# A change to a kernel

A Trainium2 kernel in raw Bass. Each change is traced through the code before it is run; then its result is given, and at the end why.

## The inputs

From the reference program:

~~~python
D_MODEL = 1024
BATCH = 1
SEQ = 256
DEPTH = 2
GRID_W = 64
CTX_LEN = 256
N_MIXERS = 2
N_ATTN_LAYERS = (DEPTH + 1) // 2
N_HGRN_LAYERS = DEPTH // 2
EPS = 1e-6
HEAD_DIM = 64
N_HEADS = D_MODEL // HEAD_DIM
N_KV_HEADS = 4
GROUP = N_HEADS // N_KV_HEADS
WINDOW = 128
BLOCK = 128
ROPE_THETA = 10000.0
ATTN_IN_W = (N_HEADS + 2 * N_KV_HEADS) * HEAD_DIM
HG_EXPAND = 128
HG_HEADS = D_MODEL // HG_EXPAND
HG_DK = HG_EXPAND
HG_DV = D_MODEL // HG_HEADS
HG_DF = HG_HEADS * HG_DK
HG_CHUNK = 32
HG_SPLITS = [HG_DF, 2 * HG_DF, 3 * HG_DF, 3 * HG_DF + D_MODEL]
HG_IN_W = 3 * HG_DF + 2 * D_MODEL
D_FF = 2816
CONV_W = 3
SWA_HEADS = 8
SWA_KV_HEADS = 2
SWA_HEAD_DIM = 64
SWA_WINDOW = 128
SWA_BLOCK = 128
GLA_HEADS = 4
GLA_DK = D_MODEL // 2 // GLA_HEADS
GLA_DV = D_MODEL // GLA_HEADS
GLA_GATE_RANK = 16
GLA_TAU = 16.0
GLA_CHUNK = 64
SWA_Q_W = SWA_HEADS * SWA_HEAD_DIM
SWA_KV_W = SWA_KV_HEADS * SWA_HEAD_DIM
GLA_K_W = GLA_HEADS * GLA_DK
GLA_V_W = GLA_HEADS * GLA_DV
def setup_inputs(seed=0):
    out = dict(first_inputs(seed))
    for name, value in second_inputs(seed + 1).items():
        if name != "x":
            out[name + "_2"] = value
    return out
def setup_inputs(seed=0):
    import zlib
    import numpy as np
    out = dict(_drawn_inputs(seed))
    spreads = {}
    factors = {'norm1_g': 3.311,
     'attn_q_gain': 8.0,
     'attn_k_gain': 8.0,
     'attn_sink': 8.0,
     'hgrn_o_gain': 4.027,
     'hgrn_lb_logits': 4.58,
     'ffn_conv_b': 7.127,
     'ffn1_norm_2': 4.309,
     'mix_norm_2': 3.1,
     'swa_q_norm_2': 8.0,
     'swa_k_norm_2': 8.0,
     'swa_sinks_2': 58.551,
     'gla_gate_bias_2': 3.032,
     'gla_out_norm_2': 6.448,
     'ffn2_norm_2': 5.189}
    for name, (base, spread) in spreads.items():
        noise = np.random.default_rng([zlib.crc32(name.encode()), seed]).standard_normal(out[name].shape)
        drawn = base * np.exp(spread * noise) if base else spread * noise
        out[name] = __import__('jax').numpy.asarray(drawn.astype(out[name].dtype))
    for name, factor in factors.items():
        out[name] = (out[name] * factor).astype(out[name].dtype)
    return out
~~~

## The kernel

This version passes the check below. Parts that the changes do not touch are left out, as marked.

~~~python
import math
from contextlib import ExitStack
import numpy as np
import concourse.bass as bass
from concourse import mybir
F32 = mybir.dt.float32
F32R = mybir.dt.float32r
ALU = mybir.AluOpType
ACT = mybir.ActivationFunctionType
AX_X = mybir.AxisListType.X
P = 128
D = 1024
KD = D // P
T = 256
TT = T // P
FF = 2816
KF = FF // P
HALF = KF // 2
EPS = 1e-6
HD = 64
NEG = -1.0e30
SCALE = HD ** -0.5
LEVELS = [1, 2, 4, 8, 16, 32, 64]
NL = len(LEVELS) + 1
HG_HEADS = 8
GLA_HEADS = 4
GLA_TAU = 16.0
GLA_RANK = 16
X, C = 0, 1
RAW, RING = 4, 4
SLAB = HALF * P
AHEAD = RING
ADA_FIRST, ADA_QKV, ADA_ATT = 8, 24, 16
VEC = {}
# ... lines 35 to 43 left out
VEC_W = _at
CON = {}
# ... lines 46 to 53 left out
CON_W = _at
CON_EARLY = CON["both"][0]
PAIRS = [(j, 4 + j) for j in range(4)] + [(8 + j, 12 + j) for j in range(4)]
SWA_PAIRS = [(j, 4 + j) for j in range(4)]
def plan():
    slabs, panels, start, ada = [], [], {}, []
    def add_ada(count):
        for n in range(len(ada), len(ada) + count):
            ada.append(len(panels))
            panels.append((f"ada{n // 24}", 2 * (n % 24), 2, None, D))
# ... lines 64 to 76 left out
    def ffn(phase, up, down):
        add(phase, up, 0, 2 * KF, D)
        add(phase + "_down", down, 0, 2 * KD, SLAB)
# ... lines 80 to 103 left out
    def tiles(w):
        k, n = w.shape
        return w.reshape(k // P, P, n // P, P).transpose(2, 1, 0, 3).reshape(n // P, P, k)
    def token_major(w):
        n = w.shape[1]
        return w.reshape(2, 4, P, n // 256, 256).transpose(3, 0, 2, 1, 4).reshape(2 * (n // 256), P, D)
    def down(w):
        return w.reshape(2, HALF, P, KD, P).transpose(3, 0, 2, 1, 4).reshape(2 * KD, P, SLAB)
    def pairs(first, second):
        return np.stack([first, second], 1).reshape(-1, P, first.shape[-1])
    def cat(*parts):
        return np.ascontiguousarray(np.concatenate(parts, 0))
# ... lines 116 to 138 left out
        qa, ka, va, qb, kb, vb, rb, lr, ga, gb = (w[:, i:j] for i, j in zip(cut[:-1], cut[1:]))
# ... lines 140 to 154 left out
    def put(name, value):
        at, width = VEC[name]
        vec[:value.shape[0], at:at + width] = value.reshape(value.shape[0], -1)
    def cols(v):
        return np.moveaxis(v.reshape(*v.shape[:-1], -1, P), -1, 0)
    def twice(v):
        return np.moveaxis(np.concatenate([v, v], -1), -1, 0)
    def rows(v):
        return np.broadcast_to(v.reshape(1, -1), (P, v.size))
# ... lines 164 to 190 left out
    def put(name, value):
        at, width = CON[name]
        con[:, at:at + width] = value.reshape(P, width)
# ... lines 194 to 221 left out
CONVS = {"ffn0_x": 0, "ffn0_c": 1, "ffn1": 2}
def tile_plan(start, n_slabs):
    freed, first, count = [], {}, {"v": 0, "a": 0}
    def add(phase, who):
        first.setdefault(phase, len(freed))
        for w in who:
            count[w] += 1
            freed.append((w, count[w]))
# ... lines 230 to 247 left out
def build(nc, dram, out):
    slabs, panels, start, ada = plan()
    freed, first_tile = tile_plan(start, len(slabs))
    with ExitStack() as ctx:
        scopes = [ctx]
        def sb(name, shape, dt=F32):
            return scopes[-1].enter_context(nc.sbuf_tensor(name, shape, dt))
        def sem(name):
            return ctx.enter_context(nc.semaphore(name))
        raw = [sb(f"raw{n}", [P, 2, SLAB]) for n in range(RAW)]
        w_hi = [sb(f"w_hi{n}", [P, SLAB], F32R) for n in range(RING)]
        w_lo = [sb(f"w_lo{n}", [P, SLAB], F32R) for n in range(RING)]
        res = [sb("res_x", [P, KD, T]), sb("res_c", [P, KD, T])]
        h_hi = sb("h_hi", [P, KD, T], F32R)
        h_lo = sb("h_lo", [P, KD, T], F32R)
        h_fp = sb("h_fp", [P, KD, T])
# ... lines 264 to 267 left out
        WIDE = ADA_QKV - 2
        c_wide = sb("c_wide", [P, KD, 2 * WIDE + 2])
        lb = sb("lb", [P, 4, KD])
# ... lines 271 to 275 left out
        gate = [sb(f"gate{n}", [P, T]) for n in range(2)]
        prod = [sb(f"prod{n}", [P, T]) for n in range(2)]
        def V(name, *shape):
            at, width = VEC[name]
            v = vec[:, at:at + width]
            return v if not shape else v.rearrange(shape[0], **shape[1])
        def K(name, cols=None):
            at, width = CON[name]
            return con[:, at:at + (cols or width)]
# ... lines 285 to 289 left out
        psum = [ctx.enter_context(nc.psum_tensor(f"bank{n}", [P, 512], F32)) for n in range(8)]
        NORM, ADA, SUMS, TURN = 4, 5, 6, 7
# ... lines 292 to 297 left out
        lo_ready = sem("lo_ready")
        slab_used = sem("slab_used")
        freed_v = sem("freed_v")
        freed_a = sem("freed_a")
# ... lines 302 to 322 left out
        def freed_by(o):
            who, n = freed[o]
            return (freed_v if who == "v" else freed_a), n
# ... lines 326 to 337 left out
        def split_hi(act, k, i=0):
            if k >= len(slabs):
                return
            p, place, width = slabs[k]
            if place == 0:
                act.wait_ge(raw_ready[p % RAW], 16 * (p // RAW + 1) + i * 16)
            if k >= RING:
                act.wait_ge(slab_used, k - RING + 1 + i * 8)
            act.activation(w_hi[k % RING][:, 0:width], raw[p % RAW][:, place, 0:width], ACT.Copy)\
                .then_inc(hi_ready, 1)
        def split_lo(dve, k, i=0):
            if k >= len(slabs):
                return
            p, place, width = slabs[k]
            dve.wait_ge(hi_ready, k + 1 + i * 8)
            dve.tensor_tensor(w_lo[k % RING][:, 0:width], raw[p % RAW][:, place, 0:width],
                              w_hi[k % RING][:, 0:width], ALU.subtract).then_inc(lo_ready, 1)
        def three(pe, out_ap, a_hi, a_lo, b_hi, b_lo, start, stop):
            pe.matmul(out_ap, a_hi, b_hi, start=start, stop=False)
            pe.matmul(out_ap, a_hi, b_lo, start=False, stop=False)
            return pe.matmul(out_ap, a_lo, b_hi, start=False, stop=stop)
        def multiply(pe, k, o, hi, lo, blocks=KD, first=True, last=True, k0=0, i=0, lap=4, norm=None):
            pe.wait_ge(lo_ready, k + 1 + i * lap)
            bank = psum[o % 4][:, 0:T]
            for b in range(blocks):
                w = slice(b * P, (b + 1) * P)
                if norm is not None:
                    pe.wait_ge(h_ready, KD * norm + b + 1)
                mm = three(pe, bank, w_hi[k % RING][:, w], w_lo[k % RING][:, w], hi[:, k0 + b, :], lo[:, k0 + b, :],
                           first and b == 0, last and b == blocks - 1)
            mm.then_inc(slab_used, 1)
        def bank_free(pe, o):
            if o >= 4:
                pe.wait_ge(*freed_by(o - 4))
        def multiply_tokens(pe, k, o, part, groups=4, width=256, norm=None):
            pe.wait_ge(lo_ready, k + 1)
            for t in range(TT):
                for b in range(groups):
# ... lines 376 to 384 left out
        ADA_PARTS = [(0, ADA_FIRST), (ADA_FIRST, ADA_QKV), (ADA_FIRST + ADA_QKV, ADA_ATT)]
        ADA_BANK = [psum[ADA], psum[ADA], psum[3]]
# ... lines 387 to 398 left out
        def ada_turn_pe(pe, part):
            rows = ADA_PARTS[part][1]
            pe.wait_ge(ada_rows, part + 1)
            for q in range(4):
                mm = pe.transpose(ADA_BANK[part][:, q * rows:(q + 1) * rows],
                                  conv[q // 2][0:rows, (q % 2) * P:(q % 2 + 1) * P], K("ident")[0:rows, 0:rows])
            mm.then_inc(ada_turned, 1)
# ... lines 406 to 427 left out
        def norm_act(act, n, t, base_freed, shift, s_before, mod_parts=None):
            act.wait_ge(eps_set, 1)
            act.activation(warm[:], eps[:], ACT.Sqrt)
            if n:
                act.wait_ge(h_ready, KD * n)
            for k in range(KD):
                if base_freed is None:
                    act.wait_ge((x_in, ctx_in)[t], 16)
                else:
                    act.wait_ge(*freed_by(base_freed + k))
                act.activation(h_fp[:, k, :], res[t][:, k, :], ACT.Square).then_inc(sq_ready, 1)
            act.wait_ge(norm_sum, n + 1)
            act.activation(rms[:], psum[NORM][:, 0:T], ACT.Sqrt, bias=eps[:], scale=1.0 / D).then_inc(rms_ready, 1)
            if s_before:
                act.wait_ge(slab_used, s_before)
            if mod_parts:
                act.wait_ge(mod_ready, mod_parts)
            for k in range(KD):
                act.wait_ge(h_fp_ready, KD * n + k + 1)
                if shift is None:
                    act.activation(h_hi[:, k, :], h_fp[:, k, :], ACT.Copy).then_inc(h_hi_ready, 1)
                else:
                    act.activation(h_hi[:, k, :], h_fp[:, k, :], ACT.Identity, bias=shift(k)).then_inc(h_hi_ready, 1)
        def norm_pe(pe, n):
            for k in range(KD):
                pe.wait_ge(sq_ready, KD * n + k + 1)
                mm = pe.matmul(psum[NORM][:, 0:T], K("ones"), h_fp[:, k, :], start=k == 0, stop=k == KD - 1)
            mm.then_inc(norm_sum, 1)
# ... lines 456 to 464 left out
        def norm_lo(dve, n, k, shift):
            dve.wait_ge(h_hi_ready, KD * n + k + 1)
            if shift is None:
                ins = dve.tensor_tensor(h_lo[:, k, :], h_fp[:, k, :], h_hi[:, k, :], ALU.subtract)
            else:
                ins = dve.scalar_tensor_tensor(h_lo[:, k, :], h_fp[:, k, :], shift(k), h_hi[:, k, :],
                                               ALU.add, ALU.subtract)
            ins.then_inc(h_ready, 1)
# ... lines 473 to 530 left out
        def ffn_up(eng, step, phase, n_ffn, conv_layer):
            with eng.Fori(0, 5) as i:
                for j in range(4):
                    step(eng, phase, n_ffn, conv_layer, j, i * 4 + j, i, i)
            for j in range(20, KF):
                step(eng, phase, n_ffn, conv_layer, j, j, None)
        def ffn_down_act(act, phase):
            for j in range(2 * KD):
                split_hi(act, start[phase + "_down"] + j + AHEAD)
        def residual_dve(dve, phase, t, gain, halves=1):
            s0, o0 = start[phase], first_tile[phase]
            for j in range(KD):
                dve.wait_ge(slab_used, s0 + halves * (j + 1))
                dve.scalar_tensor_tensor(res[t][:, j, :], psum[(o0 + j) % 4][:, 0:T], gain(j), res[t][:, j, :],
                                         ALU.mult, ALU.add).then_inc(freed_v, 1)
                for k in range(halves):
                    split_lo(dve, s0 + halves * j + k + AHEAD)
        def linear_pe(pe, phase, hi, lo, ready=None):
            s0, o0 = start[phase], first_tile[phase]
            for j in range(KD):
                bank_free(pe, o0 + j)
                if ready:
                    ready(j)
                multiply(pe, s0 + j, o0 + j, hi, lo)
        def region():
            scopes.append(ExitStack())
        def close():
            scopes.pop().close()
# ... lines 559 to 580 left out
        hg_v = sb("hg_v", [P, TT, D])
        hg_s = res[C][:].rearrange("p h (d v) -> p h d v", d=2)
        hg_sq = sb("hg_sq", [P, T])
        hg_root = sb("hg_root", [P, T])
        hg_o_hi = sb("hg_o_hi", [P, KD, T], F32R)
        hg_o_lo = sb("hg_o_lo", [P, KD, T], F32R)
        hg_sig = [[h_fp[:, 2 * d + n, :] for n in range(2)] for d in range(2)]
        hg_q = [sb(f"hg_q{n}", [P, T]) for n in range(2)]
        hg_g = [sb(f"hg_g{n}", [P, T]) for n in range(2)]
        hg_k = [[sb(f"hg_k{d}{n}", [P, T]) for n in range(2)] for d in range(2)]
        hg_p = [[sb(f"hg_p{d}{n}", [P, T]) for n in range(2)] for d in range(2)]
        hg_r = [sb(f"hg_r{d}", [P, T]) for d in range(2)]
        hg_u = [sb(f"hg_u{n}", [P, T]) for n in range(2)]
        hg_w = [sb(f"hg_w{n}", [P, T]) for n in range(2)]
        hg_a = [sb(f"hg_a{n}", [P, TT, P]) for n in range(2)]
        hg_kt = h_fp[:, 4:6, :].rearrange("p a (b q) -> p (a b) q", q=P)
# ... lines 597 to 645 left out
        ot_hi = sem("ot_hi")
        ot_ready = sem("ot_ready")
        sig_ready = sem("sig_ready")
        f_ready = sem("f_ready")
        decay_b = sem("decay_b")
        decay_f = sem("decay_f")
        kd_ready = sem("kd_ready")
        kd_ready_b = sem("kd_ready_b")
        kt_done = sem("kt_done")
        kt_ready = sem("kt_ready")
        state_done = sem("state_done")
        state_ready = sem("state_ready")
        uw_ready = sem("uw_ready")
        a_done = sem("a_done")
        a_ready = sem("a_ready")
        pv_done = sem("pv_done")
        lin_sq = sem("lin_sq")
# ... lines 663 to 676 left out
        r_set = sem("r_set")
# ... lines 678 to 683 left out
        def nsink_dve(dve, link):
            link(dve.tensor_scalar(nsink[:, 0:16], V("sink"), -1.0, None, ALU.mult))
            link(dve.tensor_scalar(nsink[:, 16:32], V("swa_sink"), -1.0, None, ALU.mult))
# ... lines 687 to 828 left out
        def turn_act(act, hi, tiles, n0):
            for f in range(tiles):
                act.wait_ge(ot_done, n0 + f + 1)
                act.activation(hi[:, f, :], psum[f % 2][:, 0:T], ACT.Copy).then_inc(ot_hi, 1)
        def turn_dve(dve, hi, lo, tiles, n0):
            for f in range(tiles):
                dve.wait_ge(ot_hi, n0 + f + 1)
                dve.tensor_tensor(lo[:, f, :], psum[f % 2][:, 0:T], hi[:, f, :], ALU.subtract).then_inc(ot_ready, 1)
        STEPS = [1, 2, 4, 8, 16, 32, 64, 128]
        NSTEP = len(STEPS)
        done = {"b": 0, "f": 0}
        def decay_step(eng, way, p, r, m, heads=False):
# ... lines 841 to 851 left out
        def decay_f_step(dve, p, r, m, heads=False):
            decay_step(dve, "f", p, r, m, heads)
        def decay_b_step(pool, p, r, m):
            decay_step(pool, "b", p, r, m)
        def values_pe(pe, phase, first_slab, groups, o, norm=None):
            s0 = start[phase] + first_slab
            for g in range(groups):
                bank_free(pe, o + 2 * g)
                bank_free(pe, o + 2 * g + 1)
                for part in range(2):
                    multiply_tokens(pe, s0 + 2 * g + part, o + 2 * g, part, norm=norm if g == 0 else None)
        def values_act(act, phase, first_slab, groups, o, dst):
            s0 = start[phase] + first_slab
            for g in range(groups):
                act.wait_ge(slab_used, s0 + 2 * g + 2)
                for t in range(TT):
                    act.activation(dst[:, t, g * 256:(g + 1) * 256], psum[(o + 2 * g + t) % 4][:, 0:256], ACT.Copy)\
                        .then_inc(freed_a, 1)
                for part in range(2):
                    split_hi(act, s0 + 2 * g + part + AHEAD)
        def hg_forget_act(act, s, o, n, d):
            act.wait_ge(slab_used, s + 1)
            if n >= 2:
                act.wait_ge(f_ready, n - 1)
            act.activation(hg_sig[d][n % 2], psum[o % 4][:, 0:T], ACT.Sigmoid).then_inc(freed_a, 1)
        def hgc_pe(pe):
            phase = "hg_c"
            s0, o0 = start[phase], first_tile[phase]
            values_pe(pe, phase, 0, 4, o0, norm=4)
            for h in range(HG_HEADS + 1):
                if h < HG_HEADS:
                    for d in range(2):
                        k = 8 + 2 * h + d
                        bank_free(pe, o0 + k)
                        multiply(pe, s0 + k, o0 + k, h_hi, h_lo)
                if h >= 1:
                    g = h - 1
                    pe.wait_ge(kd_ready, g + 1)
                    pe.wait_ge(kd_ready_b, g + 1)
                    if g:
                        pe.wait_ge(kt_ready, g)
                    for d in range(2):
                        for t in range(TT):
                            mm = pe.transpose(psum[TURN][:, (2 * d + t) * P:(2 * d + t + 1) * P],
                                              hg_r[d][:, t * P:(t + 1) * P], K("ident"))
                    mm.then_inc(kt_done, 1)
                    pe.wait_ge(kt_ready, g + 1)
                    if g:
                        pe.wait_ge(state_ready, g)
                    for d in range(2):
                        for t in range(TT):
                            mm = pe.matmul(psum[SUMS][:, d * P:(d + 1) * P], hg_kt[:, 2 * d + t, :],
                                           hg_v[:, t, g * P:(g + 1) * P], start=t == 0, stop=t == TT - 1)
                    mm.then_inc(state_done, 1)
        def hgc_act(act):
            phase = "hg_c"
            s0, o0 = start[phase], first_tile[phase]
            values_act(act, phase, 0, 4, o0, hg_v)
            for h in range(HG_HEADS + 1):
                if h < HG_HEADS:
                    for d in range(2):
                        k = 8 + 2 * h + d
                        hg_forget_act(act, s0 + k, o0 + k, h, d)
                        split_hi(act, s0 + k + AHEAD)
                if h >= 1:
                    g = h - 1
                    act.wait_ge(kt_done, g + 1)
                    if g:
                        act.wait_ge(state_done, g)
                    act.activation(hg_kt, psum[TURN][:].rearrange("p (b q) -> p b q", q=P), ACT.Copy)\
                        .then_inc(kt_ready, 1)
                    act.wait_ge(state_done, g + 1)
                    act.activation(hg_s[:, g, :, :], psum[SUMS][:, 0:2 * P].rearrange("p (d v) -> p d v", v=P), ACT.Copy)\
                        .then_inc(state_ready, 1)
        def hg_start_head(dve, link, h, n, o_f, o_b):
            if 2 <= n < HG_HEADS + 2:
                dve.wait_ge(kd_ready_b, min(n - 1, HG_HEADS))
            for d, o in ((0, o_f), (1, o_b)):
                dve.wait_ge(*freed_by(o))
                link(dve.tensor_scalar(hg_p[d][n % 2][:], hg_sig[d][n % 2], lb[:, 3, h:h + 1], lb[:, 2, h:h + 1],
                                       ALU.mult, ALU.add))
                ins = dve.tensor_scalar(hg_k[d][n % 2][:], hg_p[d][n % 2][:], -1.0, 1.0, ALU.mult, ALU.add)
            ins.then_inc(f_ready, 1)
        def hgc_dve(dve, link):
            phase = "hg_c"
            s0, o0 = start[phase], first_tile[phase]
            for k in range(8):
                split_lo(dve, s0 + k + AHEAD)
            for h in range(HG_HEADS):
                k = 8 + 2 * h
                hg_start_head(dve, link, h, h, o0 + k, o0 + k + 1)
                dve.wait_ge(f_ready, h + 1)
                if h:
                    dve.wait_ge(kt_done, h)
                link(dve.memset(hg_r[0][:], 1.0))
                for m in STEPS[:4]:
                    decay_f_step(dve, hg_p[0][h % 2][:], hg_r[0][:], m)
                split_lo(dve, s0 + k + AHEAD)
                for m in STEPS[4:]:
                    decay_f_step(dve, hg_p[0][h % 2][:], hg_r[0][:], m)
                dve.tensor_tensor(hg_r[0][:], hg_r[0][:], hg_k[0][h % 2][:], ALU.mult).then_inc(kd_ready, 1)
                split_lo(dve, s0 + k + 1 + AHEAD)
        def hgc_pool(pool):
            for h in range(HG_HEADS):
                pool.wait_ge(f_ready, h + 1)
                if h:
                    pool.wait_ge(kt_done, h)
                pool.memset(hg_r[1][:], 1.0).then_inc(r_set, 1)
                pool.wait_ge(r_set, h + 1)
                for m in STEPS:
                    decay_b_step(pool, hg_p[1][h % 2][:], hg_r[1][:], m)
                pool.tensor_tensor(hg_r[1][:], hg_r[1][:], hg_k[1][h % 2][:], ALU.mult).then_inc(kd_ready_b, 1)
        PARTS = [(0, 1), (2, 3), (4, 5, 6), (7, 8, 9)]
        LV = 9
        def hgx_unit_pe(pe, h, l):
            n = HG_HEADS + h
            q = hg_q[n % 2]
            if l < LV:
                a = LV * h + l
                pe.wait_ge(uw_ready, 10 * h + l + 1)
                if l >= 2 or h:
                    pe.wait_ge(a_ready, a - 1)
                for c in range(TT):
                    other = 1 - c if l == 8 else c
                    u = (q if l == 0 else hg_u[l % 2])[:, other * P:(other + 1) * P]
                    mm = pe.matmul(psum[4 + a % 2][:, c * P:(c + 1) * P], hg_w[l % 2][:, c * P:(c + 1) * P], u,
                                   start=True, stop=True)
                mm.then_inc(a_done, 1)
            if 1 <= l:
                a = LV * h + l - 1
                pe.wait_ge(a_ready, a + 1)
                if l == 1 and h:
                    pe.wait_ge(lin_norm, h)
                for c in range(TT):
                    to = 1 - c if l - 1 == 8 else c
                    mm = pe.matmul(psum[SUMS][:, to * P:(to + 1) * P], hg_v[:, c, h * P:(h + 1) * P],
                                   hg_a[a % 2][:, c, :], start=l == 1 and c == 0, stop=False, skip_group_check=True)
                mm.then_inc(pv_done, 1)
            if l == LV:
                pe.wait_ge(uw_ready, 10 * h + 10)
                for d in range(2):
                    mm = pe.matmul(psum[SUMS][:, 0:T], hg_s[:, h, d, :], hg_u[d][:], start=False, stop=d == 1,
                                   skip_group_check=True)
                mm.then_inc(pv_done, 1)
        def hgx_sum_pe(pe, h):
            pe.wait_ge(lin_sq, h + 1)
            if h:
                pe.wait_ge(lin_rms, h)
            pe.matmul(psum[TURN][:, 0:T], K("ones"), hg_sq[:], start=True, stop=True).then_inc(lin_sum, 1)
        def hgx_pe(pe):
            phase = "hg_x"
            s0, o0 = start[phase], first_tile[phase]
            values_pe(pe, phase, 0, 4, o0, norm=5)
            for h in range(HG_HEADS + 1):
                for part in range(4):
                    if h < HG_HEADS:
                        k = 8 + 4 * h + part
                        bank_free(pe, o0 + k)
                        multiply(pe, s0 + k, o0 + k, h_hi, h_lo)
                    if h >= 2 and part == 0:
                        hgx_sum_pe(pe, h - 2)
                    if h >= 1:
                        if h == 1 and part == 0:
                            pe.wait_ge(*freed_by(o0 + 7))
                            pe.wait_ge(state_ready, HG_HEADS)
                        for l in PARTS[part]:
                            hgx_unit_pe(pe, h - 1, l)
            hgx_sum_pe(pe, HG_HEADS - 1)
        def hgx_unit_dve(dve, link, h, l):
            n = HG_HEADS + h
            q, kf, kb = hg_q[n % 2], hg_k[0][n % 2], hg_k[1][n % 2]
            pf, pb, rf, rb = hg_p[0][n % 2], hg_p[1][n % 2], hg_r[0], hg_r[1]
            if l == 0:
                dve.wait_ge(*freed_by(first_tile["hg_x"] + 8 + 4 * h + 3))
                if h == 0:
                    dve.wait_ge(kt_done, HG_HEADS)
                if h:
                    dve.wait_ge(pv_done, 10 * h)
                link(dve.memset(rf[:], 1.0))
                dve.tensor_tensor(hg_w[0][:], kf[:], kb[:], ALU.add).then_inc(uw_ready, 1)
            else:
                if l >= 2:
                    decay_f_step(dve, pf[:], rf[:], STEPS[l - 2])
                    dve.wait_ge(decay_b, 2 * (NSTEP * (HG_HEADS + h) + l - 1))
                if l == 1:
                    dve.wait_ge(r_set, HG_HEADS + h + 1)
                if l >= 2:
                    dve.wait_ge(a_done, LV * h + l - 1)
                if l == LV:
                    dve.wait_ge(a_done, LV * h + LV)
                    dve.tensor_tensor(hg_u[0][:], q[:], pf[:], ALU.mult)
                    dve.tensor_tensor(hg_u[1][:], q[:], pb[:], ALU.mult).then_inc(uw_ready, 1)
                else:
                    m = STEPS[l - 1]
                    def half(x, c):
                        return x[:].rearrange("p (b c m) -> p b c m", c=2, m=m)[:, :, c, :]
                    u, w = hg_u[l % 2], hg_w[l % 2]
                    dve.tensor_tensor(half(u, 1), half(q, 1), half(pf, 1), ALU.mult)
                    dve.tensor_tensor(half(u, 0), half(q, 0), half(pb, 0), ALU.mult)
                    dve.tensor_tensor(half(w, 0), half(kf, 0), half(rf, 0), ALU.mult)
                    dve.tensor_tensor(half(w, 1), half(kb, 1), half(rb, 1), ALU.mult).then_inc(uw_ready, 1)
            if l >= 1:
                a = LV * h + l - 1
                dve.wait_ge(a_done, a + 1)
                if a >= 2:
                    dve.wait_ge(pv_done, 10 * ((a - 2) // LV) + (a - 2) % LV + 1)
                at = psum[4 + a % 2][:, 0:T].rearrange("p (c t) -> p c t", t=P)
                if l - 1 == 8:
                    ins = dve.tensor_copy(hg_a[a % 2][:], at)
                else:
                    mask = K("both")[:, (l - 1) * P:l * P].unsqueeze(1).to_broadcast([P, TT, P])
                    ins = dve.tensor_tensor(hg_a[a % 2][:], at, mask, ALU.mult)
                ins.then_inc(a_ready, 1)
        def hgx_out_dve(dve, link, h):
            n = HG_HEADS + h
            dve.wait_ge(lin_rms, h + 1)
            link(dve.reciprocal(rstd[:], hg_root[:]))
            dve.scalar_tensor_tensor(conv[0][:], psum[SUMS][:, 0:T], V("o_gain"), rstd[:], ALU.mult, ALU.mult)\
                .then_inc(lin_norm, 1)
            dve.wait_ge(lin_norm, h + 1)
            dve.tensor_tensor(prod[0][:], conv[0][:], hg_g[n % 2][:], ALU.mult).then_inc(lin_gated, 1)
            dve.wait_ge(lin_hi, h + 1)
            dve.tensor_tensor(hg_o_lo[:, h, :], prod[0][:], hg_o_hi[:, h, :], ALU.subtract).then_inc(lin_ready, 1)
        def hgx_dve(dve, link):
            phase = "hg_x"
            s0, o0 = start[phase], first_tile[phase]
            dve.wait_ge(con_in, 32)
            for k in range(8):
                split_lo(dve, s0 + k + AHEAD)
            for h in range(HG_HEADS + 1):
                n = HG_HEADS + h
                for part in range(4):
                    if h >= 1:
                        if part == 0 and h >= 2:
                            hgx_out_dve(dve, link, h - 2)
                        for l in PARTS[part]:
                            hgx_unit_dve(dve, link, h - 1, l)
                    if h < HG_HEADS:
                        k = 8 + 4 * h + part
                        split_lo(dve, s0 + k + AHEAD)
                        if part == 3:
                            hg_start_head(dve, link, h, n, o0 + k - 3, o0 + k - 2)
            hgx_out_dve(dve, link, HG_HEADS - 1)
        def hgx_act(act):
            phase = "hg_x"
            s0, o0 = start[phase], first_tile[phase]
            act.wait_ge(state_done, HG_HEADS)
            values_act(act, phase, 0, 4, o0, hg_v)
            for h in range(HG_HEADS + 1):
                n = HG_HEADS + h
                if h < HG_HEADS:
                    for part in range(4):
                        k = 8 + 4 * h + part
                        if part < 2:
                            hg_forget_act(act, s0 + k, o0 + k, n, part)
                        else:
                            act.wait_ge(slab_used, s0 + k + 1)
                            if h >= 2:
                                act.wait_ge(pv_done, 10 * (h - 1))
                                act.wait_ge(lin_gated, h - 1)
                            dst = hg_q if part == 2 else hg_g
                            act.activation(dst[n % 2][:], psum[(o0 + k) % 4][:, 0:T], ACT.Silu).then_inc(freed_a, 1)
                        if h >= 2 and part == 0:
                            hgx_out_act(act, h - 2)
                        split_hi(act, s0 + k + AHEAD)
                if h == HG_HEADS:
                    hgx_out_act(act, h - 2)
                    hgx_out_act(act, h - 1)
        def hgx_out_act(act, h):
            act.wait_ge(pv_done, 10 * h + 10)
            act.activation(hg_sq[:], psum[SUMS][:, 0:T], ACT.Square).then_inc(lin_sq, 1)
            act.wait_ge(lin_sum, h + 1)
            act.activation(hg_root[:], psum[TURN][:, 0:T], ACT.Sqrt, bias=eps[:], scale=1.0 / P).then_inc(lin_rms, 1)
            act.wait_ge(lin_gated, h + 1)
            act.activation(hg_o_hi[:, h, :], prod[0][:], ACT.Copy).then_inc(lin_hi, 1)
        def hgx_pool(pool):
            for h in range(HG_HEADS):
                n = HG_HEADS + h
                pool.wait_ge(f_ready, n + 1)
                if h == 0:
                    pool.wait_ge(kt_done, HG_HEADS)
                else:
                    pool.wait_ge(pv_done, 10 * h)
                pool.memset(hg_r[1][:], 1.0).then_inc(r_set, 1)
                pool.wait_ge(r_set, n + 1)
                for l in range(2, 10):
                    pool.wait_ge(uw_ready, 10 * h + l)
                    decay_b_step(pool, hg_p[1][n % 2][:], hg_r[1][:], STEPS[l - 2])
        UG = 17
        DG = 15
        UNITS_G = [(l, c) for l in range(8) for c in range(TT)] + [(8, 0)]
# ... lines 1143 to 1223 left out
        def gla_root(act, n, h):
            v = HG_HEADS + GLA_HEADS * n + h
            act.wait_ge(lin_sum, v + 1)
            if h >= 2:
                act.wait_ge(lin_norm, HG_HEADS + 2 * GLA_HEADS * n + 2 * (h - 1))
            act.activation(gate[h % 2][:], psum[SUMS][:, 0:T], ACT.Sqrt, bias=eps[:], scale=1.0 / (2 * P))\
                .then_inc(lin_rms, 1)
# ... lines 1231 to 1395 left out
        ATT = [att_units(X), att_units(C)]
        SWA = [swa_units(0), swa_units(1)]
        N_ATT, N_SWA = len(ATT[0]), len(SWA[0])
        def att_dst(t):
            return lambda m: att_q[t][:, m, :] if m < KD else att_k[:, m - KD, t * T:(t + 1) * T]
        def swa_dst(m):
            return swa_q[:, m, :]
        def shift(layer, norm, t):
            return lambda k: mod[:, layer, 8 * (3 * norm) + k, t:t + 1]
        def scale(layer, norm, t):
            return lambda k: mod_g[:, layer, norm, t, k:k + 1]
        def branch(layer, norm, t):
            return lambda k: mod[:, layer, 8 * (3 * norm + 2) + k, t:t + 1]
        def gains(name, n):
            return lambda k: V(name)[:, KD * n + k:KD * n + k + 1]
# ... lines 1411 to 1430 left out
        def _(pool):
            hgc_pool(pool)
            hgx_pool(pool)
            for n in range(2):
                gla_pool(pool, n)
# ... lines 1436 to 1490 left out
        def _(act):
# ... lines 1492 to 1513 left out
                ffn_down_act(act, phase)
            norm_act(act, 4, C, first_tile["ffn0_c_down"], shift(1, 0, C), start["hg_c"])
            hgc_act(act)
            act.wait_ge(f_ready, HG_HEADS)
            norm_act(act, 5, X, first_tile["ffn0_x_down"], shift(1, 0, X), start["hg_x"])
            hgx_act(act)
            for k in range(KD):
# ... lines 1521 to 1546 left out
            def link(ins):
                steps[0] += 1
                ins.then_inc(v_step, 1)
                dve.wait_ge(v_step, steps[0])
# ... lines 1551 to 1631 left out
def kernel(**inputs):
# ... lines 1633 to 1639 left out
    for name, a in host.items():
        sent[f"in_{name}"] = a
        dram[name] = nc.dram_tensor(f"in_{name}", a.shape, _mybir.dt.from_np(a.dtype), kind="ExternalInput").ap()
    out = nc.dram_tensor("out", (P, KD, T), F32, kind="ExternalOutput").ap()
# ... lines 1644 to 1648 left out
~~~

## The check

Each version is built for the chip and then run in the instruction-level simulator with its race detector on. The run must end, and the outputs must be finite and agree with the reference within bounds. A version can fail by a data race, a semaphore race, a deadlock, NaN or inf, wrong values, a read of memory that it has not written, or a refusal by the build. The simulator fills memory that was never written with NaN and refuses most reads of bytes that still belong to an earlier tile. The race detector takes semaphore waits and drains, with what follows from them, as order. Queue order serves between TensorE's matmuls and transposes, except in the row-tile case below; on another engine it does not order a compute instruction's write after an earlier compute instruction's read, whatever the distance. It also counts as data races, when nothing orders them, two engines on one PSUM bank and 32-partition quadrant, reads included; two matmuls from different row tiles of one tiling mode into one bank and quadrant; and two Pool instructions in which different Q7 cores both read or both write the same 16 partitions, the cores being counted from each operand's start partition. A wait on an engine's compute instruction covers its earlier compute instructions. Most reads of SBUF or PSUM bytes last written under another tensor's name are refused, padding included.

## Change 1, to the kernel above

~~~diff
--- before.py
+++ after.py
@@ -366,6 +366,15 @@
                 mm = three(pe, bank, w_hi[k % RING][:, w], w_lo[k % RING][:, w], hi[:, k0 + b, :], lo[:, k0 + b, :],
                            first and b == 0, last and b == blocks - 1)
             mm.then_inc(slab_used, 1)
+        def multiply_half(pe, k, o, hi, lo, half):
+            if half == 0:
+                pe.wait_ge(lo_ready, k + 1)
+            for b in range(half * KD // 2, (half + 1) * KD // 2):
+                w = slice(b * P, (b + 1) * P)
+                mm = three(pe, psum[o % 4][:, 0:T], w_hi[k % RING][:, w], w_lo[k % RING][:, w], hi[:, b, :], lo[:, b, :],
+                           b == 0, b == KD - 1)
+            if half:
+                mm.then_inc(slab_used, 1)
         def bank_free(pe, o):
             if o >= 4:
                 pe.wait_ge(*freed_by(o - 4))
@@ -584,7 +593,6 @@
         hg_root = sb("hg_root", [P, T])
         hg_o_hi = sb("hg_o_hi", [P, KD, T], F32R)
         hg_o_lo = sb("hg_o_lo", [P, KD, T], F32R)
-        hg_sig = [[h_fp[:, 2 * d + n, :] for n in range(2)] for d in range(2)]
         hg_q = [sb(f"hg_q{n}", [P, T]) for n in range(2)]
         hg_g = [sb(f"hg_g{n}", [P, T]) for n in range(2)]
         hg_k = [[sb(f"hg_k{d}{n}", [P, T]) for n in range(2)] for d in range(2)]
@@ -646,6 +654,7 @@
         ot_hi = sem("ot_hi")
         ot_ready = sem("ot_ready")
         sig_ready = sem("sig_ready")
+        p_set = sem("p_set")
         f_ready = sem("f_ready")
         decay_b = sem("decay_b")
         decay_f = sem("decay_f")
@@ -656,6 +665,7 @@
         state_done = sem("state_done")
         state_ready = sem("state_ready")
         uw_ready = sem("uw_ready")
+        uw_ready_b = sem("uw_ready_b")
         a_done = sem("a_done")
         a_ready = sem("a_ready")
         pv_done = sem("pv_done")
@@ -869,69 +879,72 @@
                         .then_inc(freed_a, 1)
                 for part in range(2):
                     split_hi(act, s0 + 2 * g + part + AHEAD)
+        def hg_decays(d, n):
+            return gate[d] if n < HG_HEADS and n % 2 else hg_r[d]
         def hg_forget_act(act, s, o, n, d):
+            h, u = n % HG_HEADS, 2 * n + d
             act.wait_ge(slab_used, s + 1)
-            if n >= 2:
-                act.wait_ge(f_ready, n - 1)
-            act.activation(hg_sig[d][n % 2], psum[o % 4][:, 0:T], ACT.Sigmoid).then_inc(freed_a, 1)
+            if 2 <= n < HG_HEADS + 2:
+                act.wait_ge((kd_ready, kd_ready_b)[d], n - 1)
+            elif n >= 2:
+                act.wait_ge(pv_done, 10 * (h - 1))
+            p = hg_p[d][n % 2]
+            act.activation(p[:], psum[o % 4][:, 0:T], ACT.Sigmoid).then_inc(freed_a, 1)
+            act.wait_ge(*freed_by(o))
+            act.activation(p[:], p[:], ACT.Identity, scale=lb[:, 3, h:h + 1], bias=lb[:, 2, h:h + 1]).then_inc(p_set, 1)
+            act.wait_ge(p_set, u + 1)
+            act.activation(hg_k[d][n % 2][:], p[:], ACT.Identity, scale=-1.0, bias=1.0).then_inc(f_ready, 1)
         def hgc_pe(pe):
             phase = "hg_c"
             s0, o0 = start[phase], first_tile[phase]
             values_pe(pe, phase, 0, 4, o0, norm=4)
             for h in range(HG_HEADS + 1):
-                if h < HG_HEADS:
-                    for d in range(2):
+                g = h - 1
+                for d in range(2):
+                    if h < HG_HEADS:
                         k = 8 + 2 * h + d
                         bank_free(pe, o0 + k)
                         multiply(pe, s0 + k, o0 + k, h_hi, h_lo)
-                if h >= 1:
-                    g = h - 1
-                    pe.wait_ge(kd_ready, g + 1)
-                    pe.wait_ge(kd_ready_b, g + 1)
-                    if g:
-                        pe.wait_ge(kt_ready, g)
-                    for d in range(2):
-                        for t in range(TT):
-                            mm = pe.transpose(psum[TURN][:, (2 * d + t) * P:(2 * d + t + 1) * P],
-                                              hg_r[d][:, t * P:(t + 1) * P], K("ident"))
-                    mm.then_inc(kt_done, 1)
-                    pe.wait_ge(kt_ready, g + 1)
-                    if g:
-                        pe.wait_ge(state_ready, g)
-                    for d in range(2):
-                        for t in range(TT):
-                            mm = pe.matmul(psum[SUMS][:, d * P:(d + 1) * P], hg_kt[:, 2 * d + t, :],
-                                           hg_v[:, t, g * P:(g + 1) * P], start=t == 0, stop=t == TT - 1)
-                    mm.then_inc(state_done, 1)
+                    if h >= 1 and d == 0:
+                        pe.wait_ge(kd_ready, g + 1)
+                        pe.wait_ge(kd_ready_b, g + 1)
+                        if g:
+                            pe.wait_ge(kt_ready, g)
+                        for way in range(2):
+                            for t in range(TT):
+                                mm = pe.transpose(psum[TURN][:, (2 * way + t) * P:(2 * way + t + 1) * P],
+                                                  hg_decays(way, g)[:, t * P:(t + 1) * P], K("ident"))
+                        mm.then_inc(kt_done, 1)
+                    if h >= 1 and d == 1:
+                        pe.wait_ge(kt_ready, g + 1)
+                        if g:
+                            pe.wait_ge(state_ready, g)
+                        for way in range(2):
+                            for t in range(TT):
+                                mm = pe.matmul(psum[SUMS][:, way * P:(way + 1) * P], hg_kt[:, 2 * way + t, :],
+                                               hg_v[:, t, g * P:(g + 1) * P], start=t == 0, stop=t == TT - 1)
+                        mm.then_inc(state_done, 1)
         def hgc_act(act):
             phase = "hg_c"
             s0, o0 = start[phase], first_tile[phase]
             values_act(act, phase, 0, 4, o0, hg_v)
             for h in range(HG_HEADS + 1):
-                if h < HG_HEADS:
-                    for d in range(2):
+                g = h - 1
+                for d in range(2):
+                    if h < HG_HEADS:
                         k = 8 + 2 * h + d
                         hg_forget_act(act, s0 + k, o0 + k, h, d)
                         split_hi(act, s0 + k + AHEAD)
-                if h >= 1:
-                    g = h - 1
-                    act.wait_ge(kt_done, g + 1)
-                    if g:
-                        act.wait_ge(state_done, g)
-                    act.activation(hg_kt, psum[TURN][:].rearrange("p (b q) -> p b q", q=P), ACT.Copy)\
-                        .then_inc(kt_ready, 1)
-                    act.wait_ge(state_done, g + 1)
-                    act.activation(hg_s[:, g, :, :], psum[SUMS][:, 0:2 * P].rearrange("p (d v) -> p d v", v=P), ACT.Copy)\
-                        .then_inc(state_ready, 1)
-        def hg_start_head(dve, link, h, n, o_f, o_b):
-            if 2 <= n < HG_HEADS + 2:
-                dve.wait_ge(kd_ready_b, min(n - 1, HG_HEADS))
-            for d, o in ((0, o_f), (1, o_b)):
-                dve.wait_ge(*freed_by(o))
-                link(dve.tensor_scalar(hg_p[d][n % 2][:], hg_sig[d][n % 2], lb[:, 3, h:h + 1], lb[:, 2, h:h + 1],
-                                       ALU.mult, ALU.add))
-                ins = dve.tensor_scalar(hg_k[d][n % 2][:], hg_p[d][n % 2][:], -1.0, 1.0, ALU.mult, ALU.add)
-            ins.then_inc(f_ready, 1)
+                    if h >= 1 and d == 0:
+                        act.wait_ge(kt_done, g + 1)
+                        if g:
+                            act.wait_ge(state_done, g)
+                        act.activation(hg_kt, psum[TURN][:].rearrange("p (b q) -> p b q", q=P), ACT.Copy)\
+                            .then_inc(kt_ready, 1)
+                    if h >= 1 and d == 1:
+                        act.wait_ge(state_done, g + 1)
+                        act.activation(hg_s[:, g, :, :], psum[SUMS][:, 0:2 * P].rearrange("p (d v) -> p d v", v=P),
+                                       ACT.Copy).then_inc(state_ready, 1)
         def hgc_dve(dve, link):
             phase = "hg_c"
             s0, o0 = start[phase], first_tile[phase]
@@ -939,29 +952,30 @@
                 split_lo(dve, s0 + k + AHEAD)
             for h in range(HG_HEADS):
                 k = 8 + 2 * h
-                hg_start_head(dve, link, h, h, o0 + k, o0 + k + 1)
-                dve.wait_ge(f_ready, h + 1)
-                if h:
-                    dve.wait_ge(kt_done, h)
-                link(dve.memset(hg_r[0][:], 1.0))
+                p, decays = hg_p[0][h % 2][:], hg_decays(0, h)[:]
+                if h >= 2:
+                    dve.wait_ge(kt_done, h - 1)
+                dve.wait_ge(f_ready, 2 * h + 1)
+                link(dve.memset(decays, 1.0))
                 for m in STEPS[:4]:
-                    decay_f_step(dve, hg_p[0][h % 2][:], hg_r[0][:], m)
+                    decay_f_step(dve, p, decays, m)
                 split_lo(dve, s0 + k + AHEAD)
                 for m in STEPS[4:]:
-                    decay_f_step(dve, hg_p[0][h % 2][:], hg_r[0][:], m)
-                dve.tensor_tensor(hg_r[0][:], hg_r[0][:], hg_k[0][h % 2][:], ALU.mult).then_inc(kd_ready, 1)
+                    decay_f_step(dve, p, decays, m)
+                dve.tensor_tensor(decays, decays, hg_k[0][h % 2][:], ALU.mult).then_inc(kd_ready, 1)
                 split_lo(dve, s0 + k + 1 + AHEAD)
         def hgc_pool(pool):
             for h in range(HG_HEADS):
-                pool.wait_ge(f_ready, h + 1)
-                if h:
-                    pool.wait_ge(kt_done, h)
-                pool.memset(hg_r[1][:], 1.0).then_inc(r_set, 1)
+                decays = hg_decays(1, h)[:]
+                if h >= 2:
+                    pool.wait_ge(kt_done, h - 1)
+                pool.wait_ge(f_ready, 2 * h + 2)
+                pool.memset(decays, 1.0).then_inc(r_set, 1)
                 pool.wait_ge(r_set, h + 1)
                 for m in STEPS:
-                    decay_b_step(pool, hg_p[1][h % 2][:], hg_r[1][:], m)
-                pool.tensor_tensor(hg_r[1][:], hg_r[1][:], hg_k[1][h % 2][:], ALU.mult).then_inc(kd_ready_b, 1)
-        PARTS = [(0, 1), (2, 3), (4, 5, 6), (7, 8, 9)]
+                    decay_b_step(pool, hg_p[1][h % 2][:], decays, m)
+                pool.tensor_tensor(decays, decays, hg_k[1][h % 2][:], ALU.mult).then_inc(kd_ready_b, 1)
+        HALVES = [(0,), (1,), (2,), (3, 4), (5,), (6,), (7, 8), (9,)]
         LV = 9
         def hgx_unit_pe(pe, h, l):
             n = HG_HEADS + h
@@ -969,6 +983,8 @@
             if l < LV:
                 a = LV * h + l
                 pe.wait_ge(uw_ready, 10 * h + l + 1)
+                if l:
+                    pe.wait_ge(uw_ready_b, LV * h + l)
                 if l >= 2 or h:
                     pe.wait_ge(a_ready, a - 1)
                 for c in range(TT):
@@ -989,6 +1005,7 @@
                 mm.then_inc(pv_done, 1)
             if l == LV:
                 pe.wait_ge(uw_ready, 10 * h + 10)
+                pe.wait_ge(uw_ready_b, LV * h + LV)
                 for d in range(2):
                     mm = pe.matmul(psum[SUMS][:, 0:T], hg_s[:, h, d, :], hg_u[d][:], start=False, stop=d == 1,
                                    skip_group_check=True)
@@ -1003,26 +1020,30 @@
             s0, o0 = start[phase], first_tile[phase]
             values_pe(pe, phase, 0, 4, o0, norm=5)
             for h in range(HG_HEADS + 1):
-                for part in range(4):
+                for step in range(8):
                     if h < HG_HEADS:
-                        k = 8 + 4 * h + part
-                        bank_free(pe, o0 + k)
-                        multiply(pe, s0 + k, o0 + k, h_hi, h_lo)
-                    if h >= 2 and part == 0:
+                        k = 8 + 4 * h + step // 2
+                        if step % 2 == 0:
+                            bank_free(pe, o0 + k)
+                        multiply_half(pe, s0 + k, o0 + k, h_hi, h_lo, step % 2)
+                    if h >= 2 and step == 0:
                         hgx_sum_pe(pe, h - 2)
                     if h >= 1:
-                        if h == 1 and part == 0:
+                        if h == 1 and step == 0:
                             pe.wait_ge(*freed_by(o0 + 7))
                             pe.wait_ge(state_ready, HG_HEADS)
-                        for l in PARTS[part]:
+                        for l in HALVES[step]:
                             hgx_unit_pe(pe, h - 1, l)
             hgx_sum_pe(pe, HG_HEADS - 1)
+        def half(x, l, side):
+            return x[:].rearrange("p (b c m) -> p b c m", c=2, m=STEPS[l - 1])[:, :, side, :]
         def hgx_unit_dve(dve, link, h, l):
             n = HG_HEADS + h
             q, kf, kb = hg_q[n % 2], hg_k[0][n % 2], hg_k[1][n % 2]
-            pf, pb, rf, rb = hg_p[0][n % 2], hg_p[1][n % 2], hg_r[0], hg_r[1]
+            pf, rf = hg_p[0][n % 2], hg_r[0]
             if l == 0:
                 dve.wait_ge(*freed_by(first_tile["hg_x"] + 8 + 4 * h + 3))
+                dve.wait_ge(f_ready, 2 * n + 2)
                 if h == 0:
                     dve.wait_ge(kt_done, HG_HEADS)
                 if h:
@@ -1032,24 +1053,15 @@
             else:
                 if l >= 2:
                     decay_f_step(dve, pf[:], rf[:], STEPS[l - 2])
-                    dve.wait_ge(decay_b, 2 * (NSTEP * (HG_HEADS + h) + l - 1))
-                if l == 1:
-                    dve.wait_ge(r_set, HG_HEADS + h + 1)
                 if l >= 2:
                     dve.wait_ge(a_done, LV * h + l - 1)
                 if l == LV:
                     dve.wait_ge(a_done, LV * h + LV)
-                    dve.tensor_tensor(hg_u[0][:], q[:], pf[:], ALU.mult)
-                    dve.tensor_tensor(hg_u[1][:], q[:], pb[:], ALU.mult).then_inc(uw_ready, 1)
+                    dve.tensor_tensor(hg_u[0][:], q[:], pf[:], ALU.mult).then_inc(uw_ready, 1)
                 else:
-                    m = STEPS[l - 1]
-                    def half(x, c):
-                        return x[:].rearrange("p (b c m) -> p b c m", c=2, m=m)[:, :, c, :]
                     u, w = hg_u[l % 2], hg_w[l % 2]
-                    dve.tensor_tensor(half(u, 1), half(q, 1), half(pf, 1), ALU.mult)
-                    dve.tensor_tensor(half(u, 0), half(q, 0), half(pb, 0), ALU.mult)
-                    dve.tensor_tensor(half(w, 0), half(kf, 0), half(rf, 0), ALU.mult)
-                    dve.tensor_tensor(half(w, 1), half(kb, 1), half(rb, 1), ALU.mult).then_inc(uw_ready, 1)
+                    dve.tensor_tensor(half(u, l, 1), half(q, l, 1), half(pf, l, 1), ALU.mult)
+                    dve.tensor_tensor(half(w, l, 0), half(kf, l, 0), half(rf, l, 0), ALU.mult).then_inc(uw_ready, 1)
             if l >= 1:
                 a = LV * h + l - 1
                 dve.wait_ge(a_done, a + 1)
@@ -1076,21 +1088,17 @@
             phase = "hg_x"
             s0, o0 = start[phase], first_tile[phase]
             dve.wait_ge(con_in, 32)
-            for k in range(8):
+            for k in range(7):
                 split_lo(dve, s0 + k + AHEAD)
             for h in range(HG_HEADS + 1):
-                n = HG_HEADS + h
-                for part in range(4):
+                for step in range(8):
                     if h >= 1:
-                        if part == 0 and h >= 2:
+                        if step == 0 and h >= 2:
                             hgx_out_dve(dve, link, h - 2)
-                        for l in PARTS[part]:
+                        for l in HALVES[step]:
                             hgx_unit_dve(dve, link, h - 1, l)
-                    if h < HG_HEADS:
-                        k = 8 + 4 * h + part
-                        split_lo(dve, s0 + k + AHEAD)
-                        if part == 3:
-                            hg_start_head(dve, link, h, n, o0 + k - 3, o0 + k - 2)
+                    if step % 2 == 0 and 4 * h + step // 2 <= 4 * HG_HEADS:
+                        split_lo(dve, s0 + 7 + 4 * h + step // 2 + AHEAD)
             hgx_out_dve(dve, link, HG_HEADS - 1)
         def hgx_act(act):
             phase = "hg_x"
@@ -1127,16 +1135,27 @@
         def hgx_pool(pool):
             for h in range(HG_HEADS):
                 n = HG_HEADS + h
-                pool.wait_ge(f_ready, n + 1)
+                q, kb, pb, rb = hg_q[n % 2], hg_k[1][n % 2], hg_p[1][n % 2], hg_r[1]
                 if h == 0:
                     pool.wait_ge(kt_done, HG_HEADS)
                 else:
                     pool.wait_ge(pv_done, 10 * h)
-                pool.memset(hg_r[1][:], 1.0).then_inc(r_set, 1)
+                pool.memset(rb[:], 1.0).then_inc(r_set, 1)
                 pool.wait_ge(r_set, n + 1)
-                for l in range(2, 10):
-                    pool.wait_ge(uw_ready, 10 * h + l)
-                    decay_b_step(pool, hg_p[1][n % 2][:], hg_r[1][:], STEPS[l - 2])
+                pool.wait_ge(f_ready, 2 * n + 2)
+                pool.wait_ge(*freed_by(first_tile["hg_x"] + 8 + 4 * h + 3))
+                for l in range(1, LV + 1):
+                    if l >= 2:
+                        decay_b_step(pool, pb[:], rb[:], STEPS[l - 2])
+                        pool.wait_ge(a_done, LV * h + l - 1)
+                    if l == LV:
+                        pool.wait_ge(a_done, LV * h + LV)
+                        pool.tensor_tensor(hg_u[1][:], q[:], pb[:], ALU.mult).then_inc(uw_ready_b, 1)
+                    else:
+                        u, w = hg_u[l % 2], hg_w[l % 2]
+                        pool.tensor_tensor(half(u, l, 0), half(q, l, 0), half(pb, l, 0), ALU.mult)
+                        pool.tensor_tensor(half(w, l, 1), half(kb, l, 1), half(rb, l, 1), ALU.mult)\
+                            .then_inc(uw_ready_b, 1)
         UG = 17
         DG = 15
         UNITS_G = [(l, c) for l in range(8) for c in range(TT)] + [(8, 0)]
@@ -1514,7 +1533,6 @@
                 ffn_down_act(act, phase)
             norm_act(act, 4, C, first_tile["ffn0_c_down"], shift(1, 0, C), start["hg_c"])
             hgc_act(act)
-            act.wait_ge(f_ready, HG_HEADS)
             norm_act(act, 5, X, first_tile["ffn0_x_down"], shift(1, 0, X), start["hg_x"])
             hgx_act(act)
             for k in range(KD):
~~~

### Trace

1. The hunks, in order.
- `multiply_half`: new, one slab product in two halves. Touches `lo_ready`, `slab_used`, `psum[o % 4]`, `w_hi`, `w_lo`.
- `hg_sig` in `h_fp` goes. New semaphores `p_set`, `uw_ready_b`.
- `hg_decays`: odd heads below 8 use `gate[d]`, others `hg_r[d]`.
- `hg_forget_act`: ScalarE now writes `hg_p` and `hg_k`; `f_ready` counts 2 per head.
- `hgc_pe`, `hgc_act`: transposes move between d=0 and d=1, state matmuls after d=1. `hg_start_head` goes.
- `hgc_dve`, `hgc_pool`: two decay buffers per way, `kt_done` waited at `h - 1`.
- `HALVES` replaces `PARTS`; `hgx_unit_pe` waits `uw_ready_b`; `hgx_pe` has 8 steps.
- `hgx_unit_dve` keeps the forward halves; `hgx_dve` moves its splits; `hgx_pool` takes the backward halves.
- The `f_ready` wait before norm 5 goes.

2. Do the `hg_p`, `hg_k` rewrites on ScalarE wait for their readers? n=2, d=0 waits `kd_ready` 1, given after head 0's last read of `hg_k[0][0]`. n=9 waits 8, which is head 7. n=10 (h=2) waits `pv_done` 10, and PE's tenth increment of head 0 follows its waits on `uw_ready` 10 and `uw_ready_b` 9. Covered in all three.

3. The in-place chain: Sigmoid increments `freed_a`, `act.wait_ge(*freed_by(o))` orders it before Identity, and `p_set` at u+1 orders Identity before the `hg_k` write. u runs 0, 1, ... 31 in issue order, so each count fits. Scale and bias are `[P,1]` operands or immediates, forms the Trainium skill's page "ScalarE: Activation LUTs" describes.

4. Is `lb` visible to ScalarE? Its writers are left out. If they are VectorE instructions placed anywhere before `hgc_dve`, the first forget waits `slab_used` for slab s0+8, whose `lo_ready` comes from `split_lo` at k=4 inside `hgc_dve`, later than them. Nothing printed speaks against it.

5. `gate` as decay buffer: first written at h=1 by `memset` on each engine after `f_ready` 3 or 4. Those follow norm 4, which waits on the down projection of `ffn0_c`, so the feed-forward users are finished. Head 3 rewrites it after `kt_done` 2, the transposes of head 1. The write is under the name `gate` and PE reads through the same helper.

6. `hgc` waits, trip h=2. PE: multiply slab s0+12, then transposes of head 1 wait `kd_ready` 2 and `kd_ready_b` 2. VectorE's head 1 needs `f_ready` 3 and a split of slab s0+14, whose `split_hi` ScalarE issued after forget(1,0). ScalarE's `kt_done` 2 wait comes after forget(2,0), which needs only the first multiply. It moves. At h=8 only the tail runs, with `state_done` 8 reached before norm 5, which also protects `hg_kt` in `h_fp`. With `hg_sig` gone, the removed `f_ready` wait guarded nothing else in `h_fp`.

7. `hgx_dve` splits: 7 first (s0+4..s0+10), then s0+11 at h=0 step 0, up to s0+43 at h=8 step 0. The old last one was 8+28+3+4 = 43. Counts agree. Slab s0+11+j needs ScalarE's index j-1, which PE finishes before its index j. No cycle here.

8. `hgx_pool`, head 0. l=1 reads `half(pb, 1, 0)` into `hg_u[1]` and `half(rb, 1, 1)` into `hg_w[1]`, then increments `uw_ready_b`. l=2 begins at once with `decay_b_step(pool, pb[:], rb[:], STEPS[0])`. Does anything order that update after the two reads?
The old code had `pool.wait_ge(uw_ready, 10 * h + l)` in front of the decay step, and the reads were VectorE's; that wait went with the block. The new `pool.wait_ge(a_done, LV * h + l - 1)` stands after the decay step. Nothing on Pool waits `uw_ready_b`.
The body of `decay_step` is left out. The old VectorE wait on `decay_b` at 2 per step before reading `pb` and `rb` shows it updates them and increments twice. A wait inside on earlier `decay_b` counts covers only instructions before those increments; l=1's reads come later. The first write of the step is therefore not behind them.

9. Do the bytes meet? The level-1 unit and the following decay both use m = 1. The backward products extend over side 0 of `pb` and side 1 of `rb`, the same halves just read. The check takes no queue order on Pool for a write after an earlier read, at any distance. This is a write-after-read with no semaphore, recurring at l=3 through 9: for l=5, unit 4's reads meet the decay with m=8.
Contrast VectorE: unit l-1 ends with `dve.wait_ge(a_done, a + 1)`, which returns through PE from `uw_ready` before its next decay. Its forward side is ordered.

10. Backward operands otherwise: u and w are SBUF, legal for Pool, all from partition 0 so cores match. VectorE and Pool write opposite sides of `hg_u` and `hg_w`. At l=9 both wait `a_done` 9h+9 before overwriting. `hg_q` is behind `freed_by` of tile 8+4h+3. These close.

11. `hgx_pe` at h=2. Step 0: `multiply_half(..., 0)` on slab s0+16 gives no increment, then `hgx_sum_pe(pe, 0)` waits `lin_sq` 1. ScalarE, unchanged at h=2 part 0, first runs `hg_forget_act`, waiting `slab_used` s0+17, and only afterwards `hgx_out_act(act, 0)`, the source of `lin_sq` 1. The increment to s0+17 comes from half 1 at PE step 1, behind the blocked sum. PE waits on ScalarE and ScalarE on PE: a certain hang, if the run gets there. At h=0 and h=1 no sum is issued, so both trips pass.

12. Ranking. Two faults stand. The hang needs loop trip h=2, entirely on printed lines. The Pool race falls on head 0 between l=1 and l=2, in trip h=1, before PE can reach h=2 and independent of timing, since no semaphore path exists. It leans on `decay_step` writing `pb` or `rb` in its first instruction, which the old waits indicate. A detector working as instructions execute meets the race first; the hang is the alternative. The forecast is a data race in `hgx_pool`, and a pass is practically excluded.

Verdict before the run: it fails with a data race (chance of passing: 2 in 100).

### Result

The version deadlocked.

~~~text
DeadlockException: Deadlock detected!
simulate(): machine quiescent with 17 timeline(s) still parked — deadlock:
  Core 0: ACT waits for PE, PE waits for ACT.
  The program has branches, so an instruction said to be still to come may never run.
  Core 0: ACT is stuck at I-16322 (EventSemaphore, just before kernel.py:892): slab_used (Sem110) is 200 and must be >= 201. PE I-6265 (Matmult, kernel.py:358) would add 1, bu
~~~

## Trying a fix

Step 11 found this hang: ACT's I-16322 is the `slab_used` wait of `hg_forget_act`, at 200 of 201, and PE I-6265, cut off at "bu", is likely half 1 behind `hgx_sum_pe`. ScalarE must give `lin_sq` first; delaying the sum would also require moving `hgx_out_dve`.

~~~diff
--- before.py
+++ after.py
@@ -1111,4 +1111,6 @@
                     for part in range(4):
                         k = 8 + 4 * h + part
+                        if h >= 2 and part == 0:
+                            hgx_out_act(act, h - 2)
                         if part < 2:
                             hg_forget_act(act, s0 + k, o0 + k, n, part)
@@ -1120,6 +1122,4 @@
                             dst = hg_q if part == 2 else hg_g
                             act.activation(dst[n % 2][:], psum[(o0 + k) % 4][:, 0:T], ACT.Silu).then_inc(freed_a, 1)
-                        if h >= 2 and part == 0:
-                            hgx_out_act(act, h - 2)
                         split_hi(act, s0 + k + AHEAD)
                 if h == HG_HEADS:
~~~

`hgx_out_act` needs only `pv_done` of the earlier trip, then PE's sum and VectorE's `hgx_out_dve`, both in step 0 before anything that needs the new forget. PE then reaches half 1. Counts stay. The risk is step 8's Pool race; but the passing VectorE code also read `rf` just before `decay_f_step`, its `a_done` wait covering one level less, so `decay_step` likely orders such reads itself. A pass is likely. Chance of passing: 80 in 100.

The patched version passed the check.

The pass confirms that the cycle of step 11 is gone with `hgx_out_act` ahead of the forget, and that the check finds no race in the unchanged `hgx_pool`; the patched version was not run on a chip. It cures the fault and gives up an overlap: from h=2 the first Sigmoid waits for the earlier head's output. The try's view that `decay_step` orders such reads itself is a guess at left-out lines.

## Why change 1 failed

The rule comes from the code: each queue issues its waits in order, so an increment that stands behind a blocked wait cannot release that wait. Before the change, the whole `multiply` and its `slab_used` increment stood ahead of `hgx_sum_pe`. A chip would hang too, since the waits can never be met, a cause that the Trainium skill's page "Debugging Trainium Hangs" lists.

The trace in hindsight. Step 11 found the reported fault and called it certain if the run gets there. Step 12 then ranked above it a Pool race that leans on left-out lines.

That race rests on step 8: "The first write of the step is therefore not behind them." This asserts a property of the unseen `decay_step`. The old wait on `decay_b` showed two increments per step, but not which instruction writes `pb` or `rb`, nor what it waits for first. A wait on the step's own first increment would also cover the earlier product reads for any later write in that step. Step 8 counted only older increments.

Step 9's contrast is false. In unit l-1, `a` is `LV * h + l - 2`, so `dve.wait_ge(a_done, a + 1)` covers the PE work of unit l-2 and not the products that unit l-1 has just read. VectorE's next `decay_f_step` therefore follows those reads with no printed wait on them, the same pattern as on Pool. The version before the change had that pattern on VectorE too and passed, which was a sign that this check does not report it here.

The patched version keeps `hgx_pool` unchanged, and the check reported no race there. That refutes the forecast race for this check, not every hazard on a chip. Step 9's write-after-read with no semaphore and step 12's "no semaphore path exists" are therefore neither confirmed nor excluded by the pass. Whether anything closes it cannot be read from the printed lines, since the body of `decay_step` is left out. Step 12's "practically excluded" was right about a pass, though because of the hang in step 11. Step 6's "which needs only the first multiply" leaves out that forget(2,0) also waits for `kd_ready` 1; head 0 gives that count without anything from trip 2, so the step's result holds.

To carry over. When a semaphore increment moves later in its queue, as when a product is split, check each wait that it now stands behind: does the producer for that wait stand, directly or through other queues, behind a wait for the moved increment? Rank a cycle closed on printed lines above a race that depends on an unseen body.
